# A change to a kernel

A Trainium2 kernel in raw Bass. Each change is traced through the code before it is run; then its result is given, and at the end why.

## The inputs

From the reference program:

~~~python
D_MODEL = 1024
BATCH = 1
SEQ = 128
DEPTH = 1
DEC_BATCH = 1
DEC_SEQ = 1024
PAST_LEN = 128
GRID_W = 64
D_MIX = D_MODEL
D_POOL = D_MIX // 2
POOL_WINDOWS = (2, 4, 8, 16)
POOL_GROUP = D_POOL // len(POOL_WINDOWS)
D_SSM = D_MIX - D_POOL
SSM_P = 16
SSM_G = D_SSM // SSM_P
SSM_N = 64
D_FF = 4 * D_MODEL
EPS = 1e-6
kernel_name = "hybrid_pool_s5_dit_prefix_step"
F32 = jnp.float32
_drawn_inputs = setup_inputs
def setup_inputs(seed: int = 0) -> dict:
    key = jax.random.key(seed)
    ks = iter(jax.random.split(key, 40))
    def nrm(shape, scale):
        return jax.random.normal(next(ks), shape, F32) * scale
    n_idx = jnp.arange(SSM_N, dtype=F32)
    return {
        "x_prompt": nrm((BATCH, SEQ, D_MODEL), 1.0),
        "x_sample": nrm((DEC_BATCH, DEC_SEQ, D_MODEL), 1.0),
        "state_ssm": nrm((DEC_BATCH, DEPTH, 2, SSM_G, SSM_N, 2), 0.3),
        "c": nrm((DEC_BATCH, D_MODEL), 1.0),
        "c_ctx": nrm((D_MODEL,), 1.0),
        "norm_mix": 1.0 + nrm((DEPTH, D_MODEL), 0.02),
        "norm_mlp": 1.0 + nrm((DEPTH, D_MODEL), 0.02),
        "w_ada": nrm((DEPTH, D_MODEL, 6 * D_MODEL), 0.5 * D_MODEL ** -0.5),
        "b_ada": nrm((DEPTH, 6 * D_MODEL), 0.02),
        "w_in": nrm((DEPTH, D_MODEL, D_MIX), D_MODEL ** -0.5),
        "w_out": nrm((DEPTH, D_MIX, D_MODEL), D_MIX ** -0.5),
        "pool_w": nrm((DEPTH, len(POOL_WINDOWS), POOL_GROUP, POOL_GROUP), POOL_GROUP ** -0.5),
        "pool_scale": 1.0 + nrm((DEPTH, D_POOL), 0.1),
        "ssm_a_re": -0.5 + nrm((DEPTH, 2, SSM_G, SSM_N), 0.01),
        "ssm_a_im": math.pi * n_idx + nrm((DEPTH, 2, SSM_G, SSM_N), 0.01),
        "ssm_log_dt": jax.random.uniform(next(ks), (DEPTH, 2, SSM_G), F32,
                                         math.log(1e-3), math.log(1e-1)),
        "ssm_b_re": nrm((DEPTH, 2, SSM_G, SSM_N, SSM_P), (0.5 / SSM_P) ** 0.5),
        "ssm_b_im": nrm((DEPTH, 2, SSM_G, SSM_N, SSM_P), (0.5 / SSM_P) ** 0.5),
        "ssm_c_re": nrm((DEPTH, 2, SSM_G, SSM_P, SSM_N), (0.5 / SSM_N) ** 0.5),
        "ssm_c_im": nrm((DEPTH, 2, SSM_G, SSM_P, SSM_N), (0.5 / SSM_N) ** 0.5),
        "ssm_d": nrm((DEPTH, SSM_G, SSM_P), 1.0),
        "ssm_w_glu": nrm((DEPTH, D_SSM, D_SSM), D_SSM ** -0.5),
        "w_mlp1": nrm((DEPTH, D_MODEL, D_FF), D_MODEL ** -0.5),
        "w_mlp2": nrm((DEPTH, D_FF, D_MODEL), D_FF ** -0.5),
        "norm_out": 1.0 + nrm((D_MODEL,), 0.02),
    }
def setup_inputs(seed=0):
    import zlib
    import numpy as np
    out = dict(_drawn_inputs(seed))
    spreads = {}
    factors = {'state_ssm': 4.738,
     'norm_mix': 3.119,
     'norm_mlp': 6.582,
     'pool_scale': 2.874,
     'ssm_a_re': 4.353,
     'ssm_c_re': 5.579,
     'ssm_c_im': 5.411,
     'norm_out': 2.856}
    for name, (base, spread) in spreads.items():
        noise = np.random.default_rng([zlib.crc32(name.encode()), seed]).standard_normal(out[name].shape)
        drawn = base * np.exp(spread * noise) if base else spread * noise
        out[name] = __import__('jax').numpy.asarray(drawn.astype(out[name].dtype))
    for name, factor in factors.items():
        out[name] = (out[name] * factor).astype(out[name].dtype)
    return out
~~~

## The kernel

This version passes the check below. Parts that the changes do not touch are left out, as marked.

~~~python
import concourse.bass as bass
from concourse import mybir
F32 = mybir.dt.float32
F32R = mybir.dt.float32r
ALU = mybir.AluOpType
ACT = mybir.ActivationFunctionType
P = 128
D = 1024
KB = D // P
LAT, CTX = 1024, 128
T = LAT + CTX
TT = T // P
TG = 384
NG = T // TG
L = 8
CL, CC = LAT // L, CTX // L
CH = CL + CC
G, N, SP = 32, 64, 16
Q = 2 * G
DFF = 4 * D
FC = 256
NFC = DFF // FC
ROWS, GW = 16, 64
# ... lines 24 to 26 left out
PITCH = GW + 8
PADDED = 31 * PITCH + 8
CPAD = CTX + 16
KBYTE = 1024
RESERVED = 16 * KBYTE + 128
def build(nc, x_prompt, x_sample, state_ssm, c, c_ctx, norm_mix, norm_mlp, w_ada, b_ada, w_in, w_out, pool_w,
          pool_scale, ssm_a_re, ssm_a_im, ssm_log_dt, ssm_b_re, ssm_b_im, ssm_c_re, ssm_c_im, ssm_d,
          ssm_w_glu, w_mlp1, w_mlp2, norm_out, inv_count, y_prompt, y_sample, new_state):
    V, S, PE, GP = nc.vector, nc.scalar, nc.tensor, nc.gpsimd
    def at(name, shape, offset, dt=F32):
        return nc.alloc_sbuf_tensor_at(name, list(shape), dt, offset=offset)
    R_X, R_W, R_RAW, R_A, R_U, R_P, R_S, R_C = (RESERVED + k * 512 for k in (0, 144, 208, 240, 304, 340, 376, 395))
    XH = at("x_hi", [P, KB, T], R_X, F32R)
    XL = at("x_lo", [P, KB, T], R_X + 36 * KBYTE, F32R)
# ... lines 41 to 58 stand in the diff
        for x in shape[1:]:
# ... lines 60 to 66 stand in the diff
    SR, SH, C0, NR, DEN, RD = (tiny(n, [Q, N]) for n in ("sine", "half_sine", "cosine", "nom", "den", "rden"))
    M1, M2, M3, M4 = (tiny(f"m{i}", [Q, N]) for i in range(4))
    TAB = tiny("tables", [Q, 4, P])
# ... lines 70 to 77 left out
    PR = at("pow_re", [P, L + 1, Q], R_C + 4096)
    PI = at("pow_im", [P, L + 1, Q], R_C + 6400)
    ID = at("identity", [P, P], R_C + 8704)
# ... lines 81 to 91 stand in the diff
    BIAS2 = [at(f"ada_bias2_{i}", [1, 512], o) for i, o in enumerate((R_X + 70 * KBYTE, R_A, R_A + 30 * KBYTE))]
    C1 = at("c_signed", [P, Q, SP], R_W)
# ... lines 94 to 108 left out
    Y = at("y_chunks", [P, G, CH], R_U)
# ... lines 110 to 123 left out
    HT1 = [at(f"h1_tile{i}", [P, KB, P], o3 + 24 * KBYTE + i * 4 * KBYTE) for i in range(2)]
# ... lines 125 to 129 left out
    BANK = [nc.alloc_psum_tensor(f"bank{i}", [P, 512], F32) for i in range(8)]
    def scratch(name, shape):
        return nc.dram_tensor(name, shape, F32, kind="Internal").ap()
# ... lines 133 to 140 stand in the diff
             "ca", "ca_ready", "sc_p", "sc_r", "sc_h", "cx_h", "gates_w", "bias_even_in", "bias_odd_in", "pw_in",
             "kk_mm", "kk_ready", "loc_in", "yd_w", "yr0", "yr1", "yr2",
# ... lines 143 to 146 left out
    s = type("Sems", (), sem)
# ... lines 148 to 159 stand in the diff
        if w < N_IN:
# ... lines 161 to 163 left out
    in_v = w_in[0].rearrange("(k p) n -> p k n", p=P)
# ... lines 165 to 175 left out
        cols = slice((g + 1) * TG, (g + 2) * TG)
# ... lines 177 to 179 left out
    def turn_banks(t, odd):
        return (BANK[4], BANK[5]) if t % 2 == 0 else (BANK[odd], BANK[odd + 1])
    LAG = 3
# ... lines 183 to 185 left out
    def ctx(buf, lo, hi):
        return buf[:, PADDED + 8 + lo:PADDED + 8 + hi]
# ... lines 188 to 194 stand in the diff
        then(copy(ctx(a_, 0, CTX), POOL[:, gi, LAT:T]))
        first, last = 8 * PITCH + 8, (8 + ROWS - 1) * PITCH + 8 + GW
        for st in range(gi + 1):
            back, ahead = (1, 0) if st == 0 else (1 << (st - 1), 1 << (st - 1))
            ext = w // 2 - (1 << st)
            lo, hi = first - ext, last + ext
# ... lines 201 to 221 left out
    uds = [s.ud_w0, s.ud_w1, s.ud_w2, s.ud_w3]
    @block.sync
    def _(sp):
        def free(n):
            m = n - 4
            if m < 0:
                return
# ... lines 229 to 235 stand in the diff
                sp.wait_ge(s.w_split, N_IN + m - FIRST_GLU + 1)
        def load(n, dst, src):
            free(n)
            sp.dma_start(dst, src).then_inc(raw_in[n % 4], 16)
        def load_ada(n, i):
            part, k = PARTS[i // KB], i % KB
# ... lines 242 to 251 stand in the diff
        for i in range(4):
            load_ada(FIRST_ADA2 + i, N_ADA0 + i)
        for half in range(2):
# ... lines 255 to 258 left out
            for j in range(L):
                dst = U[j * SP:(j + 1) * SP, g0:g0 + 16, :]
# ... lines 261 to 264 left out
        for k, src in enumerate((ssm_c_re, ssm_c_im, ssm_c_re)):
# ... lines 266 to 317 left out
    def _(gp):
# ... lines 319 to 323 left out
        GP.memset(SGN[0:N, :], -1.0).then_inc(s.sgn_ready, 1)
        gp.wait_ge(s.sgn_ready, 1)
        GP.memset(SGN[N:P, :], 1.0).then_inc(s.sgn_ready, 1)
# ... lines 327 to 339 stand in the diff
            for i in range(2):
                GP.memset(PAD[i][:], 0.0).then_inc(s.pad_zero, 1)
                gp.wait_ge(s.pad_zero, 2 * gi + i + 1)
            gp.dma_start(INV[:], inv_count[gi].partition_broadcast(P)).then_inc(s.inv_in, 16)
        gp.wait_ge(s.wbt, 2 * L)
        for gi in range(4):
# ... lines 346 to 390 left out
        with gp.Fori(0, NFC) as ch:
            for i in range(18):
# ... lines 393 to 395 left out
                GP.tensor_tensor(a, a, BT[i % 4][:], ALU.add).then_inc(s.acc, 1)
    @block.scalar
    def _(act):
# ... lines 399 to 414 stand in the diff
        S.activation(SR[:], RT[:], ACT.Sin).then_inc(s.tab_sin, 1)
        S.activation(SH[:], RT[:], ACT.Sin, scale=0.5).then_inc(s.tab_sin, 1)
        def stats(t, src, dump, base):
# ... lines 418 to 440 stand in the diff
                act.wait_ge(s.cx_h, 1)
            elif w < N_IN + 4:
                act.wait_ge(s.mm_act, 84)
            elif w in (N_IN + 6, N_IN + 7):
                act.wait_ge(s.mm_act, A_STRAIGHT)
            else:
# ... lines 447 to 505 stand in the diff
            act.wait_ge(s.mm_act, a + 1)
            src = BANK[a % 4][:, 0:2 * CH].rearrange("p (g c) -> p g c", g=2)
# ... lines 508 to 518 left out
        for b in range(8):
            act.wait_ge(s.c_mm, b + 1)
            src = BANK[6 + b % 2]
            S.activation(C1[:, 8 * b:8 * b + 8, :].rearrange("p q c -> p (q c)"), src[:, 0:P], ACT.Copy, scale=CSG[:])\
             .then_inc(s.c_ready, 1)
# ... lines 524 to 559 stand in the diff
                S.activation(POOL[:, gi, g * TG:(g + 1) * TG], BANK[a % 4][:, 0:TG], ACT.Copy, scale=COL[:, 32 + gi:33 + gi])\
                 .then_inc(s.ev_act, 1)
# ... lines 562 to 590 left out
        for t in range(1, TT + LAG + 1):
            u = t - 1
            if u < TT:
# ... lines 594 to 602 stand in the diff
            if i >= 2:
# ... lines 604 to 607 left out
        def act_chunk(ch, last=False):
# ... lines 609 to 627 left out
    def _(dve):
        count = [0]
        def then(ins):
            count[0] += 1
            ins.then_inc(s.dve, 1)
            dve.wait_ge(s.dve, count[0])
        tt, ts, stt = V.tensor_tensor, V.tensor_scalar, V.scalar_tensor_tensor
        then(V.memset(PR[:, 0, :], 1.0))
        V.memset(PI[:, 0, :], 0.0).then_inc(s.tabs, 1)
        V.memset(EPSB[:], EPS).then_inc(s.tabs, 1)
# ... lines 638 to 644 stand in the diff
        then(ts(KT[:], TH[:], 0.15915494309189535, MAGIC, ALU.mult, ALU.add))
        V.tensor_scalar(KT[:], KT[:], MAGIC, None, ALU.subtract).then_inc(s.tab_th, 1)
# ... lines 647 to 671 left out
        def to_state(d, j0):
            q0 = d * G
            for j in range(j0, j0 + 4):
# ... lines 675 to 683 left out
                dve.wait_ge(s.wbt, d * L + j + 1)
        def normed(t, src, dst, base):
# ... lines 686 to 709 stand in the diff
        then(V.tensor_copy(PI[:, 1, :], tb[:, 1, :]))
# ... lines 711 to 716 left out
        for n in (1, 2, 4):
            br = PR[:, n, :].unsqueeze(1).to_broadcast([P, n, Q])
            bi = PI[:, n, :].unsqueeze(1).to_broadcast([P, n, Q])
            lo, hi = slice(1, n + 1), slice(n + 1, 2 * n + 1)
            then(tt(PR[:, hi, :], PR[:, lo, :], br, ALU.mult))
            then(tt(PT[0][:, 0:n, :], PI[:, lo, :], bi, ALU.mult))
            then(tt(PI[:, hi, :], PR[:, lo, :], bi, ALU.mult))
# ... lines 724 to 730 stand in the diff
        then(tt(TB[:], BY[:], zq(ZS), ALU.mult))
        then(tt(B1[:], B1[:], TB[:], ALU.add))
        then(tt(B2[:], BY[:], zq(ZT), ALU.mult))
# ... lines 734 to 760 stand in the diff
            elif w == 6:
# ... lines 762 to 832 left out
        then(tt(qs[0:N], end[N:P], aqv[N:P], ALU.mult))
# ... lines 834 to 842 stand in the diff
        V.tensor_copy(STO[:], BANK[6][0:Q, 0:P].rearrange("q (r n) -> q n r", r=2)).then_inc(s.fin_ready, 1)
        for g in range(NG):
            cols = slice(g * TG, (g + 1) * TG)
# ... lines 846 to 883 left out
        for t in range(TT + LAG + 1):
# ... lines 885 to 888 left out
            if 0 <= u < TT:
                if u >= 2:
# ... lines 891 to 900 stand in the diff
            dve.wait_ge(s.w_hi, ch * 4 + (w + 1))
            tt(WL[w_slot(w)][:], RAW[n % 4][:], WH[w_slot(w)][:].bitcast(F32), ALU.subtract).then_inc(s.w_split, 1)
        def square(ch, i):
            g, m = i // 2, i % 2
            cols = slice(g * TG, (g + 1) * TG)
# ... lines 906 to 920 left out
        def chunk(ch, last=False):
# ... lines 922 to 942 left out
    def _(pe):
        mm = PE.matmul
        def three(out, stat, mov, first, last):
            (sh_, sl), (mh, ml) = stat, mov
# ... lines 947 to 1011 stand in the diff
                        pe.wait_ge(s.wb_ready, b - 1)
# ... lines 1013 to 1030 left out
        for b in range(8):
            if b == 0:
                pe.wait_ge(s.cs_in, 48)
                pe.wait_ge(s.h_init, 2)
            if b >= 2:
# ... lines 1036 to 1078 stand in the diff
                mm(o[:, 0:112], B1[:, G + g, :], CA[:, G + g, SP:P], start=(i == 0), stop=False, skip_group_check=True)
                mm(o[:, 112:128], B1[:, G + g, :], C1[:, G + g, :], start=False, stop=False, skip_group_check=True)
                mm(o[:, 112:128], B1[:, g, :], C1[:, g, :], start=False, stop=False, skip_group_check=True)
# ... lines 1082 to 1088 stand in the diff
            pe.wait_ge(s.pooled, gi + 1)
            out, src = BANK[a % 4], POOL[:, gi, :]
# ... lines 1091 to 1159 left out
        def hidden(ch, outs):
            for i in outs:
                g, m = i // 2, i % 2
                if i < 4:
                    pe.wait_ge(s.ev_dve, ch * 18 + (B_STRAIGHT - 3 + i))
                else:
                    pe.wait_ge(s.ev_act, ch * 6 + (A_STRAIGHT + i - 3))
                pe.wait_ge(s.h_lo, TT + 3 * (g + 1))
                for k in range(KB):
                    w = w_slot(W1 + k // 4)
                    wh = WH[w][:].rearrange("p (k f) -> p k f", k=4)[:, k % 4, m * P:(m + 1) * P]
                    wl = WL[w][:].rearrange("p (k f) -> p k f", k=4)[:, k % 4, m * P:(m + 1) * P]
                    last = three(BANK[i % 4][:, 0:TG], (wh, wl), (XH[:, k, g * TG:(g + 1) * TG], XL[:, k, g * TG:(g + 1) * TG]),
# ... lines 1173 to 1231 left out
~~~

## The check

Each version is built for the chip and then run in the instruction-level simulator with its race detector on. The run must end, and the outputs must be finite and agree with the reference within bounds. A version can fail by a data race, a semaphore race, a deadlock, NaN or inf, wrong values, a read of memory that it has not written, or a refusal by the build. The simulator fills memory that was never written with NaN and refuses most reads of bytes that still belong to an earlier tile.

## Change 1, to the kernel above

~~~diff
--- before.py
+++ after.py
@@ -41,18 +41,18 @@
     WH = [at(f"w_hi{i}", [P, 1024], R_W + i * 8 * KBYTE, F32R) for i in range(4)]
     WL = [at(f"w_lo{i}", [P, 1024], R_W + i * 8 * KBYTE + 4 * KBYTE, F32R) for i in range(4)]
     RAW = [at(f"raw{i}", [P, 1024], R_RAW + i * 4 * KBYTE) for i in range(4)]
-    XS = [at(f"x_tile{i}", [P, D], R_W + (16 + 4 * i) * KBYTE if i < 2 else R_A + 4 * (i - 1) * KBYTE) for i in range(TT)]
+    XS = [at(f"x_tile{i}", [P, D], R_X + 4 * i * KBYTE) for i in range(TT)]
+    XT = at("x_turned", [P, KB, T], R_X + 36 * KBYTE)
+    WIN = [at(f"w_in_first{i}", [P, 1024], R_W + (16 + 4 * i) * KBYTE) for i in range(2)]
     B2 = at("b_bar_turned", [P, Q, SP], R_W + 24 * KBYTE)
     WB = at("to_state", [P, Q, P], R_A)
-    SQ0 = at("square_dump0", [P, D], R_A)
-    HT0 = [at(f"h_tile{i}", [P, KB, P], R_S + i * 4 * KBYTE) for i in range(2)]
+    SQ0 = at("square_dump0", [P, D], R_P + 8 * KBYTE)
+    BR = at("b_rows", [Q, 3, N * SP], R_A)
     PROJ = [at(f"proj{i}", [P, T], R_U + 9 * KBYTE + i * 4608) for i in range(2)]
     POOL = at("pool_in", [P, 4, T], R_P)
     U = at("u_chunks", [P, G, CH], R_U)
     BX = at("b_re_im", [P, Q, SP], R_P)
     BY = at("b_im_re", [P, Q, SP], R_P + 4 * KBYTE)
-    ROW0 = at("ada_row0", [2, 512], R_P + 8 * KBYTE)
-    BIAS0 = at("ada_bias0", [1, 2048], R_P + 10 * KBYTE)
     small = [R_U]
     def tiny(name, shape):
         n = 4
@@ -60,7 +60,7 @@
             n *= x
         small[0] += (n + 31) // 32 * 32
         return at(name, shape, small[0] - (n + 31) // 32 * 32)
-    VEC = tiny("vector_rows", [36, P])
+    VEC = tiny("vector_rows", [84, P])
     LDT = tiny("log_dt", [Q, 1])
     DT = tiny("dt", [Q, 1])
     AR, AI, EX, TH, KT, RT = (tiny(n, [Q, N]) for n in ("a_re", "a_im", "growth", "angle", "turns", "rest"))
@@ -81,11 +81,11 @@
     AQ = at("a8_im_signed", [P, Q], R_C + 9216)
     FIN = at("ctx_final", [P, Q], R_C + 9472)
     ADA = [at(f"ada_cols{i}", [P, 2, KB], R_C + 9728 + 64 * i) for i in range(4)]
-    COL = at("vector_cols", [P, 36], R_C + 9984)
-    EPSB = at("eps", [P, 1], R_C + 10144)
-    CSG = at("c_sign", [P, 1], R_C + 10176)
-    ONE = at("ones", [1, 2], R_C + 10208)
-    STAT = [at(f"stat{i}", [P, TT], R_C + 10240 + 64 * i) for i in range(3)]
+    COL = at("vector_cols", [P, 84], R_C + 9984)
+    EPSB = at("eps", [P, 1], R_C + 10336)
+    CSG = at("c_sign", [P, 1], R_C + 10368)
+    ONE = at("ones", [1, 2], R_C + 10400)
+    STAT = [at(f"stat{i}", [P, TT], R_C + 10432 + 64 * i) for i in range(3)]
     H = at("states", [P, 2, G, CH], R_X)
     CA = at("from_state", [P, Q, P], R_X + 36 * KBYTE)
     ROW2 = at("ada_row2", [2, 512], R_X + 68 * KBYTE)
@@ -133,8 +133,8 @@
     UD, YD = scratch("u_rows", (512, T)), scratch("ssm_rows", (512, T))
     GD = scratch("gates", (2, 2, D))
     names = ["raw0", "raw1", "raw2", "raw3", "ada_used", "w_hi", "w_split", "mm_act", "mm_dve", "ev_act",
-             "ev_dve", "vec_in", "dtab_in", "b_in", "bias0_in", "xt0", "xt1", "xt2", "xt3", "xt4", "xt5", "xt6", "xt7", "xt8", "id_ready", "id_zero", "sgn_ready",
-             "dve", "pe_small", "col_ready", "silu_done", "ada_mm", "row_ready", "ada_cols",
+             "ev_dve", "vec_in", "dtab_in", "b_in", "br_in", "b_turn", "b_re_out", "b_im_out", "win_in", "xt_a", "xt_d", "h0_aff_a", "h0_aff_d", "h0_hi", "h0_lo", "xt0", "xt1", "xt2", "xt3", "xt4", "xt5", "xt6", "xt7", "xt8", "id_ready", "id_zero", "sgn_ready",
+             "dve", "pe_small", "col_ready", "silu_done", "ada_mm", "row_ready",
              "tab_dt", "tab_e", "tab_th", "tab_sin", "wbt", "wbt_mm", "wb_ready", "sq", "root", "xn", "tr", "aff_d", "aff_a",
              "h_hi", "h_lo", "ud_w0", "ud_w1", "ud_w2", "ud_w3", "u_in0", "u_in1", "st_in",
              "cs_in", "inv_in", "dd_in", "dd_ready", "c_mm", "c_ready", "h0_mm", "h_init", "pad_zero", "pooled",
@@ -148,12 +148,22 @@
     x_in = [s.xt0, s.xt1, s.xt2, s.xt3, s.xt4, s.xt5, s.xt6, s.xt7, s.xt8]
     N_ADA0, N_IN, N_ADA2, N_GLU, N_OUT = 16, 8, 32, 2, 8
     FIRST_IN = N_ADA0
-    FIRST_ADA2 = FIRST_IN + N_IN
+    FIRST_ADA2 = FIRST_IN + N_IN - 2
     FIRST_GLU = FIRST_ADA2 + N_ADA2
     FIRST_OUT = FIRST_GLU + N_GLU
     FIRST_MLP = FIRST_OUT + N_OUT
     raw_in = [s.raw0, s.raw1, s.raw2, s.raw3]
     PARTS = [1, 0, 2, 3, 4, 5]
+    B_ROW = 36
+    IN_ORDER = [(0, 0), (1, 0), (0, 1), (1, 1), (0, 2), (1, 2)] + [(mb, g) for mb in range(2, KB) for g in range(NG)]
+    IN_DONE = [5, 6] + [3 * (mb + 1) for mb in range(2, KB)]
+    AFF0 = [4, 8, 16]
+    def cond_cols(g):
+        return [(0, g * TG, (g + 1) * TG)] if g < 2 else [(0, 2 * TG, LAT), (1, LAT, T)]
+    def b_cols(part):
+        return COL[:, B_ROW + KB * part:B_ROW + KB * (part + 1)]
+    def in_raw(w):
+        return WIN[w][:] if w < 2 else RAW[(FIRST_IN + w - 2) % 4][:]
     def raw_landed(eng, n):
         eng.wait_ge(raw_in[n % 4], 16 * (n // 4 + 1))
     def w_slot(w):
@@ -188,7 +198,7 @@
     def pool_window(dve, tt, then, copy, gi):
         w = 2 << gi
         dve.wait_ge(s.pad_zero, 2 * gi + 2)
-        dve.wait_ge(s.ev_act, 3 * gi + 3)
+        dve.wait_ge(s.ev_act, IN_DONE[gi])
         a_, b_ = PAD
         lat_in = POOL[:, gi, 0:LAT].rearrange("p (r c) -> p r c", c=GW)
         then(copy(grid(a_, 0, ROWS), lat_in))
@@ -229,7 +239,7 @@
             if m < FIRST_IN:
                 sp.wait_ge(s.ada_used, m + 1)
             elif m < FIRST_ADA2:
-                sp.wait_ge(s.w_split, m - FIRST_IN + 1)
+                sp.wait_ge(s.w_split, m - FIRST_IN + 3)
             elif m < FIRST_GLU:
                 sp.wait_ge(s.ada_used, N_ADA0 + m - FIRST_ADA2 + 1)
             else:
@@ -242,10 +252,11 @@
             load(n, RAW[n % 4][:], ada_v[:, k, part * D:(part + 1) * D])
         for i, (v, n) in enumerate(((c[0], 8), (c_ctx, 8), (norm_mix[0], 8), (norm_mlp[0], 8), (pool_scale[0], 4))):
             sp.dma_start(VEC[8 * i:8 * i + n, :], v.rearrange("(k p) -> k p", p=P)).then_inc(s.vec_in, 16)
+        sp.dma_start(VEC[B_ROW:B_ROW + 6 * KB, :], b_ada[0].rearrange("(k p) -> k p", p=P)).then_inc(s.vec_in, 16)
         for i in range(N_ADA0):
             load_ada(i, i)
-        for i in range(N_IN):
-            n = FIRST_IN + i
+        for i in range(2, N_IN):
+            n = FIRST_IN + i - 2
             load(n, RAW[n % 4][:].rearrange("p (k f) -> p k f", k=KB), in_v[:, :, i * P:(i + 1) * P])
         sp.wait_ge(s.wbt, 2 * L)
         sp.dma_start(ST[:].rearrange("q n r -> q (n r)"), state_ssm[0, 0].rearrange("d g n r -> (d g) (n r)")).then_inc(s.st_in, 16)
@@ -327,13 +338,13 @@
         gp.wait_ge(s.sgn_ready, 2)
         GP.memset(ONE[:], 1.0).then_inc(s.sgn_ready, 1)
         for t in range(TT):
-            if t:
-                gp.wait_ge(s.ada_used, t)
             if t < L:
                 gp.dma_start(XS[t][:], xs_v[:, t, :]).then_inc(x_in[t], 16)
             else:
                 for j in range(L):
                     gp.dma_start(XS[t][j * CC:(j + 1) * CC, :], xp_v[j]).then_inc(x_in[t], 16)
+        for w in range(2):
+            gp.dma_start(WIN[w][:].rearrange("p (k f) -> p k f", k=KB), in_v[:, :, w * P:(w + 1) * P]).then_inc(s.win_in, 16)
         def window_setup(gi):
             if gi:
                 gp.wait_ge(s.pooled, gi)
@@ -399,16 +410,17 @@
         act.dma_start(LDT[:], ssm_log_dt[0].rearrange("d g -> (d g)").unsqueeze(1)).then_inc(s.dtab_in, 16)
         act.dma_start(AR[:], ssm_a_re[0].rearrange("d g n -> (d g) n")).then_inc(s.dtab_in, 16)
         act.dma_start(AI[:], ssm_a_im[0].rearrange("d g n -> (d g) n")).then_inc(s.dtab_in, 16)
-        for k in range(2):
-            part = PARTS[k]
-            act.dma_start(BIAS0[:, k * D:(k + 1) * D], b_ada[:, part * D:(part + 1) * D]).then_inc(s.bias0_in, 16)
-        for dst, top, bot in ((BX, ssm_b_re, ssm_b_im), (BY, ssm_b_im, ssm_b_re)):
-            act.dma_start(dst[0:N], top[0].rearrange("d g n p -> n (d g) p")).then_inc(s.b_in, 16)
-            act.dma_start(dst[N:P], bot[0].rearrange("d g n p -> n (d g) p")).then_inc(s.b_in, 16)
+        for k, v in enumerate((ssm_b_re, ssm_b_im, ssm_b_re)):
+            act.dma_start(BR[:, k, :], v[0].rearrange("d g n p -> (d g) (n p)")).then_inc(s.br_in, 16)
         act.wait_ge(s.col_ready, 1)
         S.activation(COL[:, 0:16], COL[:, 0:16], ACT.Silu).then_inc(s.silu_done, 1)
         act.wait_ge(s.dtab_in, 48)
         S.activation(DT[:], LDT[:], ACT.Exp).then_inc(s.tab_dt, 1)
+        for k, (dst, done) in enumerate(((BX, s.b_re_out), (BY, s.b_im_out))):
+            act.wait_ge(s.b_turn, k + 1)
+            for hf in range(2):
+                S.activation(dst[:, :, 8 * hf:8 * hf + 8].rearrange("n q p -> n p q"),
+                             BANK[2 * k + hf][:].rearrange("n (p q) -> n p q", q=Q), ACT.Copy).then_inc(done, 1)
         act.wait_ge(s.tab_th, 1)
         S.activation(EX[:], M1[:], ACT.Exp).then_inc(s.tab_e, 1)
         act.wait_ge(s.tab_th, 2)
@@ -418,23 +430,45 @@
             S.activation(dump, src, ACT.Square, accum_out=STAT[0][:, t:t + 1]).then_inc(s.sq, 1)
             act.wait_ge(s.sq, base + t + 1)
             S.activation(STAT[1][:, t:t + 1], STAT[0][:, t:t + 1], ACT.Sqrt, bias=EPSB[:], scale=1.0 / D).then_inc(s.root, 1)
-        def affine(t, ht, ada, base):
+        def evict(t):
+            act.wait_ge(s.tr, t + 1)
+            S.activation(XT[:, 4:KB, t * P:(t + 1) * P], turn_banks(t, 2)[1][:].rearrange("p (k c) -> p k c", k=4), ACT.Copy)\
+             .then_inc(s.xt_a, 1)
+        def affine0(g):
+            for k in range(4, KB):
+                for cond, lo, hi in cond_cols(g):
+                    S.activation(XT[:, k, lo:hi], XT[:, k, lo:hi], ACT.Identity,
+                                 scale=ADA[0][:, cond, k:k + 1], bias=ADA[1][:, cond, k:k + 1]).then_inc(s.h0_aff_a, 1)
+        def round_hi0(g, hf):
+            if hf == 0:
+                act.wait_ge(s.h0_aff_d, AFF0[g])
+            else:
+                act.wait_ge(s.h0_aff_a, AFF0[g])
+            cols = slice(g * TG, (g + 1) * TG)
+            S.activation(XH[:, 4 * hf:4 * hf + 4, cols], XT[:, 4 * hf:4 * hf + 4, cols], ACT.Copy).then_inc(s.h0_hi, 1)
+        def affine(t):
             cond = 0 if t < L else 1
-            act.wait_ge(s.tr, base + t + 1)
-            if base + t >= 2:
-                act.wait_ge(s.h_lo, base + t - 1)
+            act.wait_ge(s.tr, TT + t + 1)
+            if t >= 2:
+                act.wait_ge(s.h_lo, t - 1)
             for k in range(4, KB):
-                S.activation(ht[t % 2][:, k, :], turn_banks(t, 6 if base else 2)[1][:, (k - 4) * P:(k - 3) * P], ACT.Identity,
-                             scale=ADA[ada][:, cond, k:k + 1], bias=ADA[ada + 1][:, cond, k:k + 1]).then_inc(s.aff_a, 1)
-        def round_hi(t, ht, base):
-            act.wait_ge(s.aff_a, 4 * (base + t + 1))
-            act.wait_ge(s.aff_d, 4 * (base + t + 1))
-            S.activation(XH[:, :, t * P:(t + 1) * P], ht[t % 2][:], ACT.Copy).then_inc(s.h_hi, 1)
+                S.activation(HT1[t % 2][:, k, :], turn_banks(t, 6)[1][:, (k - 4) * P:(k - 3) * P], ACT.Identity,
+                             scale=ADA[2][:, cond, k:k + 1], bias=ADA[3][:, cond, k:k + 1]).then_inc(s.aff_a, 1)
+        def round_hi(t):
+            act.wait_ge(s.aff_a, 4 * (t + 1))
+            act.wait_ge(s.aff_d, 4 * (t + 1))
+            S.activation(XH[:, :, t * P:(t + 1) * P], HT1[t % 2][:], ACT.Copy).then_inc(s.h_hi, 1)
+        def split_in(w):
+            if w < 2:
+                act.wait_ge(s.win_in, 16 * 2)
+            else:
+                raw_landed(act, FIRST_IN + w - 2)
+                act.wait_ge(s.mm_act, IN_DONE[w - 2])
+            S.activation(WH[w % 2][:], in_raw(w), ACT.Copy).then_inc(s.w_hi, 1)
         def split_hi(w, n):
             raw_landed(act, n)
             if w < N_IN:
-                if w >= 2:
-                    act.wait_ge(s.mm_act, 3 * (w - 1))
+                raise ValueError(w)
             elif w == N_IN:
                 act.wait_ge(s.mm_act, 68)
             elif w == N_IN + 1:
@@ -447,59 +481,52 @@
                 act.wait_ge(s.mm_dve, 18 * max((w - N_IN - 4) // 2, 1))
             S.activation(WH[w_slot(w)][:], RAW[n % 4][:], ACT.Copy).then_inc(s.w_hi, 1)
         act.wait_ge(s.tabs, 2)
-        for t in range(TT):
-            act.wait_ge(x_in[t], 16 if t < L else 16 * L)
-            stats(t, XS[t][:], SQ0[:], 0)
-        n_row = 0
-        for part in range(2):
+        for t in range(TT + 2):
+            if t < TT:
+                act.wait_ge(x_in[t], 16 if t < L else 16 * L)
+                stats(t, XS[t][:], SQ0[:], 0)
+            if t >= 2:
+                evict(t - 2)
+        for w in range(2):
+            split_in(w)
+        act.wait_ge(s.ada0, 2)
+        for g in range(NG):
+            affine0(g)
             for hf in range(2):
-                act.wait_ge(s.ada_mm, part + 1)
-                if n_row:
-                    act.wait_ge(s.ada_cols, n_row)
-                S.activation(ROW0[:], BANK[2 * part + hf][0:2, :], ACT.Copy).then_inc(s.row_ready, 1)
-                n_row += 1
-        act.wait_ge(s.ada0, 2)
-        affine(0, HT0, 0, 0)
-        for t in range(TT):
-            if t + 1 < TT:
-                affine(t + 1, HT0, 0, 0)
-            round_hi(t, HT0, 0)
-            if t < 2:
-                split_hi(t, FIRST_IN + t)
+                round_hi0(g, hf)
         uds = [s.ud_w0, s.ud_w1, s.ud_w2, s.ud_w3]
-        a = 0
-        for mb in range(KB):
-            for g in range(NG):
-                act.wait_ge(s.mm_act, a + 1)
-                src = BANK[a % 4][:, 0:TG]
-                if mb < 4:
-                    if a == 0:
-                        act.wait_ge(s.tabs, 4)
-                    dst = POOL[:, mb, :]
-                    dl = dst[:, 0:LAT].rearrange("p (c j) -> p j c", j=L)
-                    if g < 2:
-                        S.activation(dl[:, 3 * g:3 * g + 3, :], src.rearrange("p (j c) -> p j c", c=CL), ACT.Copy).then_inc(s.ev_act, 1)
-                    else:
-                        S.activation(dl[:, 6:8, :], src[:, 0:256].rearrange("p (j c) -> p j c", c=CL), ACT.Copy).then_inc(s.acts, 1)
-                        S.activation(dst[:, LAT:T].rearrange("p (c j) -> p j c", j=L),
-                                     src[:, 256:384].rearrange("p (j c) -> p j c", c=CC), ACT.Copy).then_inc(s.ev_act, 1)
+        for a, (mb, g) in enumerate(IN_ORDER):
+            act.wait_ge(s.mm_act, a + 1)
+            src = BANK[a % 4][:, 0:TG]
+            if mb < 4:
+                if a == 0:
+                    act.wait_ge(s.tabs, 4)
+                dst = POOL[:, mb, :]
+                dl = dst[:, 0:LAT].rearrange("p (c j) -> p j c", j=L)
+                if g < 2:
+                    S.activation(dl[:, 3 * g:3 * g + 3, :], src.rearrange("p (j c) -> p j c", c=CL), ACT.Copy).then_inc(s.ev_act, 1)
                 else:
-                    if mb >= 6:
-                        act.wait_ge(uds[mb - 6], 16)
-                    if a == 12:
-                        act.wait_ge(s.wbt, 2 * L)
-                    S.activation(PROJ[mb % 2][:, g * TG:(g + 1) * TG], src, ACT.Copy).then_inc(s.ev_act, 1)
-                a += 1
-            if mb >= 4:
-                act.wait_ge(s.ev_act, a)
-                act.dma_start(UD[(mb - 4) * P:(mb - 3) * P, :], PROJ[mb % 2][:]).then_inc(uds[mb - 4], 16)
-            if mb == 4:
-                for b in range(16):
-                    act.wait_ge(s.wbt_mm, b + 1)
-                    S.activation(WB[:, 4 * b:4 * b + 4, :].rearrange("p q c -> p (q c)"), BANK[6 + b % 2][:], ACT.Copy)\
-                     .then_inc(s.wb_ready, 1)
-            if mb + 2 < KB:
-                split_hi(mb + 2, FIRST_IN + mb + 2)
+                    S.activation(dl[:, 6:8, :], src[:, 0:256].rearrange("p (j c) -> p j c", c=CL), ACT.Copy).then_inc(s.acts, 1)
+                    S.activation(dst[:, LAT:T].rearrange("p (c j) -> p j c", j=L),
+                                 src[:, 256:384].rearrange("p (j c) -> p j c", c=CC), ACT.Copy).then_inc(s.ev_act, 1)
+            else:
+                if mb >= 6:
+                    act.wait_ge(uds[mb - 6], 16)
+                if a == 12:
+                    act.wait_ge(s.wbt, 2 * L)
+                S.activation(PROJ[mb % 2][:, g * TG:(g + 1) * TG], src, ACT.Copy).then_inc(s.ev_act, 1)
+            if g == NG - 1:
+                if mb >= 4:
+                    act.wait_ge(s.ev_act, a + 1)
+                    act.dma_start(UD[(mb - 4) * P:(mb - 3) * P, :], PROJ[mb % 2][:]).then_inc(uds[mb - 4], 16)
+                if mb == 4:
+                    for b in range(16):
+                        act.wait_ge(s.wbt_mm, b + 1)
+                        S.activation(WB[:, 4 * b:4 * b + 4, :].rearrange("p q c -> p (q c)"), BANK[6 + b % 2][:], ACT.Copy)\
+                         .then_inc(s.wb_ready, 1)
+                if mb + 2 < KB:
+                    split_in(mb + 2)
+        a = len(IN_ORDER)
         act.wait_ge(s.mm_act, 24)
         for b in range(32):
             g0, d = 2 * (b // 2), b % 2
@@ -524,36 +551,33 @@
             S.activation(C2[:, 8 * b:8 * b + 8, :].rearrange("p q c -> p (q c)"), src[:, P:2 * P], ACT.Copy, scale=-1.0)\
              .then_inc(s.c_ready, 1)
         def load_bias(k):
-            if k == 7:
-                act.wait_ge(s.ca_ready, 2 * L)
             act.dma_start(bias_row(k)[:], b_ada[:, 2 * D + 512 * k:2 * D + 512 * (k + 1)])\
                .then_inc(s.bias_odd_in if k % 2 else s.bias_even_in, 16)
-        for k in range(2):
-            load_bias(k)
-        def ada_row(k):
-            part, hf = k // 2, k % 2
-            act.wait_ge(s.ada_mm, 3 + k)
-            if k + 2 < 8:
-                load_bias(k + 2)
-            if k in (1, 2, 7):
-                act.wait_ge(s.gates_w, {1: 16, 2: 32, 7: 48}[k])
+        def gate_row(i, k):
+            act.wait_ge(s.ada_mm, i + 1)
+            if i:
+                act.wait_ge(s.gates_w, 16 * i)
             S.activation(ROW2[:], BANK[4 + k % 2][0:2, :], ACT.Copy).then_inc(s.row_ready, 1)
-            if part in (0, 3):
-                act.wait_ge(s.row_ready, 5 + k)
-                act.dma_start(GD[part // 3, :, hf * 512:hf * 512 + 512], ROW2[:]).then_inc(s.gates_w, 16)
-            else:
-                act.wait_ge(s.ada_cols, 3 + k)
-                cols = BANK[7][:, 64 + 8 * (k % 4):72 + 8 * (k % 4)].rearrange("p (k a) -> p a k", a=2)
-                dst = ADA[3 if part == 1 else 2][:, :, 4 * hf:4 * hf + 4]
-                S.activation(dst, cols, ACT.Copy).then_inc(s.acts, 1)
-        for k in range(6):
-            ada_row(k)
+            act.wait_ge(s.row_ready, i + 1)
+            act.dma_start(GD[k // 6, :, k % 2 * 512:k % 2 * 512 + 512], ROW2[:]).then_inc(s.gates_w, 16)
+        def ada_cols(i, dst):
+            act.wait_ge(s.ada_used, N_ADA0 + (2 + i) * KB)
+            S.activation(dst[:], BANK[4 + i][:, 0:2 * KB].rearrange("p (k a) -> p a k", a=2), ACT.Copy).then_inc(s.acts, 1)
+        load_bias(0)
+        load_bias(1)
+        gate_row(0, 0)
+        load_bias(6)
+        gate_row(1, 1)
+        ada_cols(0, ADA[3])
+        ada_cols(1, ADA[2])
+        act.wait_ge(s.ca_ready, 2 * L)
+        load_bias(7)
         for b in range(16):
             act.wait_ge(s.kk_mm, b + 1)
             S.activation(KK[:, 2 * b:2 * b + 2].rearrange("p g e c -> p (g e c)"), BANK[6 + b % 2][0:SP, 0:480], ACT.Copy)\
              .then_inc(s.kk_ready, 1)
-        for k in range(6, 8):
-            ada_row(k)
+        gate_row(2, 6)
+        gate_row(3, 7)
         for gi in range(4):
             act.wait_ge(s.mm_act, a + NG)
             for g in range(NG):
@@ -594,9 +618,9 @@
                 act.wait_ge(s.acc, B_STRAIGHT - 18 + 2 * (u + 1))
                 stats(u, ACC[:, u, :], SQ1[:], TT)
             if LAG <= t < TT + LAG:
-                affine(t - LAG, HT1, 2, TT)
+                affine(t - LAG)
             if t > LAG:
-                round_hi(t - LAG - 1, HT1, TT)
+                round_hi(t - LAG - 1)
         def w_hi_loop(ch, i, ahead):
             w, n = W1 + i + 4 * ahead, FIRST_MLP + i + 4 * ahead
             act.wait_ge(raw_in[n % 4], ch * 16 + 16 * (n // 4 + 1))
@@ -638,7 +662,7 @@
         then(V.memset(CSG[0:N, :], 1.0))
         then(V.memset(CSG[N:P, :], -1.0))
         dve.wait_ge(s.pe_small, 1)
-        V.tensor_copy(COL[:], BANK[7][:, 0:36]).then_inc(s.col_ready, 1)
+        V.tensor_copy(COL[:], BANK[7][:, 0:84]).then_inc(s.col_ready, 1)
         dve.wait_ge(s.tab_dt, 1)
         then(ts(M1[:], AR[:], DT[:], None, ALU.mult))
         then(ts(TH[:], AI[:], DT[:], None, ALU.mult))
@@ -686,24 +710,46 @@
             dve.wait_ge(s.root, base + t + 1)
             then(V.reciprocal(STAT[2][:, t:t + 1], STAT[1][:, t:t + 1]))
             ts(dst, src, STAT[2][:, t:t + 1], None, ALU.mult).then_inc(s.xn, 1)
-        def affine(t, ht, ada, base):
+        def evict(t):
+            dve.wait_ge(s.tr, t + 1)
+            V.tensor_copy(XT[:, 0:4, t * P:(t + 1) * P], turn_banks(t, 2)[0][:].rearrange("p (k c) -> p k c", k=4)).then_inc(s.xt_d, 1)
+        def affine0(g):
+            for k in range(4):
+                for cond, lo, hi in cond_cols(g):
+                    ts(XT[:, k, lo:hi], XT[:, k, lo:hi], ADA[0][:, cond, k:k + 1], ADA[1][:, cond, k:k + 1],
+                       ALU.mult, ALU.add).then_inc(s.h0_aff_d, 1)
+        def round_lo0(g, hf):
+            dve.wait_ge(s.h0_hi, 2 * g + hf + 1)
+            cols = slice(g * TG, (g + 1) * TG)
+            tt(XL[:, 4 * hf:4 * hf + 4, cols], XT[:, 4 * hf:4 * hf + 4, cols], XH[:, 4 * hf:4 * hf + 4, cols].bitcast(F32),
+               ALU.subtract).then_inc(s.h0_lo, 1)
+        def affine(t):
             cond = 0 if t < L else 1
-            dve.wait_ge(s.tr, base + t + 1)
-            if base + t >= 2:
-                dve.wait_ge(s.h_lo, base + t - 1)
+            dve.wait_ge(s.tr, TT + t + 1)
+            if t >= 2:
+                dve.wait_ge(s.h_lo, t - 1)
             for k in range(4):
-                ts(ht[t % 2][:, k, :], turn_banks(t, 6 if base else 2)[0][:, k * P:(k + 1) * P], ADA[ada][:, cond, k:k + 1],
-                   ADA[ada + 1][:, cond, k:k + 1], ALU.mult, ALU.add).then_inc(s.aff_d, 1)
-        def round_lo(t, ht, base):
-            dve.wait_ge(s.h_hi, base + t + 1)
-            tt(XL[:, :, t * P:(t + 1) * P], ht[t % 2][:], XH[:, :, t * P:(t + 1) * P].bitcast(F32), ALU.subtract).then_inc(s.h_lo, 1)
+                ts(HT1[t % 2][:, k, :], turn_banks(t, 6)[0][:, k * P:(k + 1) * P], ADA[2][:, cond, k:k + 1],
+                   ADA[3][:, cond, k:k + 1], ALU.mult, ALU.add).then_inc(s.aff_d, 1)
+        def round_lo(t):
+            dve.wait_ge(s.h_hi, t + 1)
+            tt(XL[:, :, t * P:(t + 1) * P], HT1[t % 2][:], XH[:, :, t * P:(t + 1) * P].bitcast(F32), ALU.subtract).then_inc(s.h_lo, 1)
+        def split_in(w):
+            dve.wait_ge(s.w_hi, w + 1)
+            tt(WL[w % 2][:], in_raw(w), WH[w % 2][:].bitcast(F32), ALU.subtract).then_inc(s.w_split, 1)
         def split_lo(w, n):
             dve.wait_ge(s.w_hi, w + 1)
             tt(WL[w_slot(w)][:], RAW[n % 4][:], WH[w_slot(w)][:].bitcast(F32), ALU.subtract).then_inc(s.w_split, 1)
-        def ada_scale(dst, cols, norm, hf):
+        def ada_part(dst, cols, part):
+            then(tt(dst[:], cols, b_cols(part).unsqueeze(1).to_broadcast([P, 2, KB]), ALU.add))
+        def ada_scale(dst, norm):
             for cond in range(2):
-                then(stt(dst[:, cond, 4 * hf:4 * hf + 4], cols[:, cond, :], 1.0,
-                         COL[:, norm + 4 * hf:norm + 4 * hf + 4], ALU.add, ALU.mult))
+                then(stt(dst[:, cond, :], dst[:, cond, :], 1.0, COL[:, norm:norm + KB], ALU.add, ALU.mult))
+        for t in range(TT + 1):
+            if t < TT:
+                normed(t, XS[t][:], XS[t][:], 0)
+            if t:
+                evict(t - 1)
         dve.wait_ge(s.pe_small, 2)
         tb = BANK[6][:, 0:4 * Q].rearrange("p (i q) -> p i q", i=4)
         then(V.tensor_copy(PR[:, 1, :], tb[:, 0, :]))
@@ -724,7 +770,8 @@
             then(tt(PT[1][:, 0:n, :], PI[:, lo, :], br, ALU.mult))
             then(tt(PR[:, hi, :], PR[:, hi, :], PT[0][:, 0:n, :], ALU.subtract))
             then(tt(PI[:, hi, :], PI[:, hi, :], PT[1][:, 0:n, :], ALU.add))
-        dve.wait_ge(s.b_in, 64)
+        dve.wait_ge(s.b_re_out, 2)
+        dve.wait_ge(s.b_im_out, 2)
         def zq(z):
             return z[:].unsqueeze(2).to_broadcast([P, Q, SP])
         then(tt(B1[:], BX[:], zq(ZR), ALU.mult))
@@ -734,27 +781,25 @@
         then(tt(TB[:], BX[:], zq(ZU), ALU.mult))
         tt(B2[:], B2[:], TB[:], ALU.add).then_inc(s.tabs, 1)
         dve.wait_ge(s.tabs, 4)
-        for t in range(TT):
-            normed(t, XS[t][:], XS[t][:], 0)
-        dve.wait_ge(s.ada_cols, 4)
-        for k in range(4):
-            cols = BANK[7][:, 64 + 8 * k:72 + 8 * k].rearrange("p (k a) -> p a k", a=2)
-            if k < 2:
-                ada_scale(ADA[0], cols, 16, k)
-            else:
-                V.tensor_copy(ADA[1][:, :, 4 * (k - 2):4 * (k - 2) + 4], cols).then_inc(s.ada0, 1)
+        for w in range(2):
+            split_in(w)
+        dve.wait_ge(s.ada_used, N_ADA0)
+        cols = [BANK[7][:, 96 + 16 * i:112 + 16 * i].rearrange("p (k a) -> p a k", a=2) for i in range(2)]
+        ada_part(ADA[0], cols[0], PARTS[0])
+        ada_part(ADA[1], cols[1], PARTS[1])
+        for cond in range(2):
+            stt(ADA[0][:, cond, :], ADA[0][:, cond, :], 1.0, COL[:, 16:16 + KB], ALU.add, ALU.mult).then_inc(s.ada0, 1)
         dve.wait_ge(s.ada0, 2)
-        affine(0, HT0, 0, 0)
-        for t in range(TT):
-            if t + 1 < TT:
-                affine(t + 1, HT0, 0, 0)
-            round_lo(t, HT0, 0)
-            if t < 2:
-                split_lo(t, FIRST_IN + t)
+        affine0(0)
+        for g in range(NG):
+            if g + 1 < NG:
+                affine0(g + 1)
+            for hf in range(2):
+                round_lo0(g, hf)
         for w in range(2, N_IN):
             if w < 6:
                 to_state((w - 2) // 2, w % 2 * 4)
-            split_lo(w, FIRST_IN + w)
+            split_in(w)
             if w == 5:
                 pool_window(dve, tt, then, V.tensor_copy, 0)
                 pool_window(dve, tt, then, V.tensor_copy, 1)
@@ -834,9 +879,10 @@
         then(tt(qs[N:P], end[0:N], aqv[0:N], ALU.mult))
         then(tt(fin, fin, ps, ALU.add))
         tt(fin, fin, qs, ALU.add).then_inc(s.cx_h, 1)
-        dve.wait_ge(s.acts, 4 + 64 + 4)
-        for cond in range(2):
-            then(stt(ADA[2][:, cond, :], ADA[2][:, cond, :], 1.0, COL[:, 24:32], ALU.add, ALU.mult))
+        dve.wait_ge(s.acts, 4 + 64 + 2)
+        ada_part(ADA[3], ADA[3][:], 3)
+        ada_part(ADA[2], ADA[2][:], 4)
+        ada_scale(ADA[2], 24)
         for w in range(2):
             split_lo(N_IN + w, FIRST_GLU + w)
         dve.wait_ge(s.fin_mm, 1)
@@ -891,10 +937,10 @@
                     dve.wait_ge(s.tr, TT + u - 1)
                 normed(u, ACC[:, u, :], XN[u % 2][:], TT)
             if LAG <= t < TT + LAG:
-                affine(t - LAG, HT1, 2, TT)
+                affine(t - LAG)
             if t > LAG:
-                round_lo(t - LAG - 1, HT1, TT)
-        dve.wait_ge(s.h_lo, 2 * TT)
+                round_lo(t - LAG - 1)
+        dve.wait_ge(s.h_lo, TT)
         dve.wait_ge(s.acc, B_STRAIGHT)
         def lo_loop(ch, i, ahead):
             w, n = W1 + i + 4 * ahead, FIRST_MLP + i + 4 * ahead
@@ -947,65 +993,71 @@
             mm(out, sh_, mh, start=first, stop=False)
             mm(out, sh_, ml, start=False, stop=False)
             return mm(out, sl, mh, start=False, stop=last)
-        pe.wait_ge(s.vec_in, 80)
+        pe.wait_ge(s.vec_in, 96)
         pe.wait_ge(s.id_ready, 1)
-        PE.transpose(BANK[7][:, 0:36], VEC[:], ID[0:36, 0:36]).then_inc(s.pe_small, 1)
-        def ada_unit(n, banks, k):
+        PE.transpose(BANK[7][:, 0:84], VEC[:], ID[0:84, 0:84]).then_inc(s.pe_small, 1)
+        pe.wait_ge(s.br_in, 48)
+        br = BR[:].rearrange("q r (n p) -> q (r n) p", p=SP)
+        for k in range(2):
+            for p in range(SP):
+                last = PE.transpose(BANK[2 * k + p // 8][:, p % 8 * Q:p % 8 * Q + Q], br[:, k * N:k * N + P, p], ID[0:Q, 0:Q])
+            last.then_inc(s.b_turn, 1)
+        def ada_cols(n, out, k, first):
             raw_landed(pe, n)
             cv = COL[:, 0:16].rearrange("p (a k) -> p a k", a=2)[:, :, k]
-            for hf in range(2):
-                last = mm(BANK[banks[hf]][0:2, :], cv, RAW[n % 4][:, hf * 512:hf * 512 + 512], start=(k == 0), stop=False)
+            for c in range(KB):
+                last = mm(out[:, 2 * c:2 * c + 2], RAW[n % 4][:, c * P:(c + 1) * P], cv, start=(first and k == 0 and c == 0), stop=(k == KB - 1),
+                          skip_group_check=True)
             last.then_inc(s.ada_used, 1)
-        pe.wait_ge(s.silu_done, 1)
-        pe.wait_ge(s.bias0_in, 32)
-        pe.wait_ge(s.sgn_ready, 3)
-        for part in range(2):
-            for k in range(KB):
-                ada_unit(part * KB + k, (2 * part, 2 * part + 1), k)
-            for hf in range(2):
-                last = mm(BANK[2 * part + hf][0:2, :], ONE[:], BIAS0[:, part * D + hf * 512:part * D + hf * 512 + 512],
-                          start=False, stop=True)
-            last.then_inc(s.ada_mm, 1)
-            if part == 0:
-                pe.wait_ge(s.tabs, 3)
-                for i in range(4):
-                    last = PE.transpose(BANK[6][:, i * Q:(i + 1) * Q], TAB[:, i, :], ID[0:Q, 0:Q])
-                last.then_inc(s.pe_small, 1)
-        for k in range(4):
-            pe.wait_ge(s.row_ready, k + 1)
-            for i in range(4):
-                last = PE.transpose(BANK[7][:, 64 + 8 * k + 2 * i:66 + 8 * k + 2 * i], ROW0[:, i * P:(i + 1) * P], ID[0:2, 0:2])
-            last.then_inc(s.ada_cols, 1)
         def turn_tile(t, src, base):
             pe.wait_ge(s.xn, base + t + 1)
-            if t >= 2:
-                pe.wait_ge(s.aff_d, 4 * (base + t - 1))
-                pe.wait_ge(s.aff_a, 4 * (base + t - 1))
+            if base == 0:
+                if t == 1:
+                    pe.wait_ge(s.b_im_out, 2)
+                if t >= 2:
+                    pe.wait_ge(s.xt_a, t - 1)
+                    pe.wait_ge(s.xt_d, t - 1)
+            elif t >= 2:
+                pe.wait_ge(s.aff_d, 4 * (t - 1))
+                pe.wait_ge(s.aff_a, 4 * (t - 1))
             for k in range(KB):
                 last = PE.transpose(turn_banks(t, 6 if base else 2)[k // 4][:, (k % 4) * P:(k % 4 + 1) * P], src[:, k * P:(k + 1) * P], ID[:])
             last.then_inc(s.tr, 1)
-        for t in range(TT):
-            turn_tile(t, XS[t], 0)
+        pe.wait_ge(s.silu_done, 1)
+        for k in range(KB):
+            ada_cols(k, BANK[7][:, 96:112], k, True)
+        pe.wait_ge(s.ada_used, KB)
+        pe.wait_ge(s.tabs, 3)
+        for i in range(4):
+            last = PE.transpose(BANK[6][:, i * Q:(i + 1) * Q], TAB[:, i, :], ID[0:Q, 0:Q])
+        last.then_inc(s.pe_small, 1)
+        for k in range(KB):
+            ada_cols(KB + k, BANK[7][:, 112:128], k, False)
+            turn_tile(k, XS[k], 0)
+        turn_tile(TT - 1, XS[TT - 1], 0)
         a = 0
         def bank_free(a):
             if a >= 4:
                 pe.wait_ge(s.ev_act, a - 3)
+            elif a < 2:
+                pe.wait_ge(s.b_re_out, 2)
             else:
-                pe.wait_ge(s.row_ready, a + 1)
-        for mb in range(KB):
-            pe.wait_ge(s.w_split, mb + 1)
+                pe.wait_ge(s.xt_a, TT)
+                pe.wait_ge(s.xt_d, TT)
+        for mb, g in IN_ORDER:
+            if g == 0:
+                pe.wait_ge(s.w_split, mb + 1)
             wh = WH[mb % 2][:].rearrange("p (k f) -> p k f", k=KB)
             wl = WL[mb % 2][:].rearrange("p (k f) -> p k f", k=KB)
-            for g in range(NG):
-                if mb == 0:
-                    pe.wait_ge(s.h_lo, 3 * (g + 1))
-                bank_free(a)
-                for k in range(KB):
-                    last = three(BANK[a % 4][:, 0:TG], (wh[:, k], wl[:, k]),
-                                 (XH[:, k, g * TG:(g + 1) * TG], XL[:, k, g * TG:(g + 1) * TG]), k == 0, k == KB - 1)
-                last.then_inc(s.mm_act, 1)
-                a += 1
-            if mb == 4:
+            bank_free(a)
+            for k in range(KB):
+                if mb == 0 and k % 4 == 0:
+                    pe.wait_ge(s.h0_lo, 2 * g + k // 4 + 1)
+                last = three(BANK[a % 4][:, 0:TG], (wh[:, k], wl[:, k]),
+                             (XH[:, k, g * TG:(g + 1) * TG], XL[:, k, g * TG:(g + 1) * TG]), k == 0, k == KB - 1)
+            last.then_inc(s.mm_act, 1)
+            a += 1
+            if (mb, g) == (4, NG - 1):
                 pe.wait_ge(s.wbt, 16)
                 for b in range(16):
                     if b >= 2:
@@ -1036,43 +1088,31 @@
                 pe.wait_ge(s.c_ready, 2 * (b - 1))
             PE.transpose(BANK[6 + b % 2][:, 0:P], CS[:, b, 0:2, :].rearrange("p k n -> p (k n)"), ID[:])
             PE.transpose(BANK[6 + b % 2][:, P:2 * P], CS[:, b, 1:3, :].rearrange("p k n -> p (k n)"), ID[:]).then_inc(s.c_mm, 1)
-        def ada_part(part):
+        def gate_part(i, part):
             for k in range(KB):
                 n = FIRST_ADA2 + part * KB + k
                 raw_landed(pe, n)
-                if k == 0:
-                    if part:
-                        pe.wait_ge(s.row_ready, 4 + 2 * part)
-                    else:
-                        pe.wait_ge(s.aff_a, 4 * TT)
-                        pe.wait_ge(s.aff_d, 4 * TT)
                 cv = COL[:, 0:16].rearrange("p (a k) -> p a k", a=2)[:, :, k]
                 for hf in range(2):
                     last = mm(BANK[4 + hf][0:2, :], cv, RAW[n % 4][:, hf * 512:hf * 512 + 512], start=(k == 0), stop=False)
                 last.then_inc(s.ada_used, 1)
             for hf in range(2):
-                pe.wait_ge(s.bias_odd_in if hf else s.bias_even_in, 16 * (part + 1))
+                pe.wait_ge(s.bias_odd_in if hf else s.bias_even_in, 16 * (i + 1))
                 mm(BANK[4 + hf][0:2, :], ONE[:], bias_row(2 * part + hf)[:], start=False, stop=True).then_inc(s.ada_mm, 1)
-                if part in (1, 2):
-                    k_ = 2 * part + hf
-                    pe.wait_ge(s.row_ready, 5 + k_)
-                    if k_ == 2:
-                        pe.wait_ge(s.c_ready, 16)
-                    else:
-                        pe.wait_ge(s.acts, 68 + k_ - 2)
-                    for i in range(4):
-                        o = 64 + 8 * (k_ % 4) + 2 * i
-                        last = PE.transpose(BANK[7][:, o:o + 2], ROW2[:, i * P:(i + 1) * P], ID[0:2, 0:2])
-                    last.then_inc(s.ada_cols, 1)
-        for part in range(3):
-            ada_part(part)
+        pe.wait_ge(s.xt_a, TT)
+        pe.wait_ge(s.xt_d, TT)
+        gate_part(0, 0)
+        pe.wait_ge(s.row_ready, 2)
+        for i in range(2):
+            for k in range(KB):
+                ada_cols(FIRST_ADA2 + (1 + i) * KB + k, BANK[4 + i], k, True)
         pe.wait_ge(s.ca_ready, 16)
         pe.wait_ge(s.dd_ready, 1)
         for b in range(16):
             if b >= 2:
                 pe.wait_ge(s.kk_ready, b - 1)
             else:
-                pe.wait_ge(s.acts, 72)
+                pe.wait_ge(s.c_ready, 16)
             for i in range(2):
                 g = 2 * b + i
                 o = BANK[6 + b % 2][0:SP, i * 240:(i + 1) * 240]
@@ -1082,7 +1122,8 @@
                 mm(o[:, 112:128], ID[0:SP, 0:SP], DD[:, g, :], start=False, stop=True, skip_group_check=True)
                 last = mm(o[:, 128:240], B1[:, g, :], CA[:, g, 0:112], start=False, stop=True, skip_group_check=True)
             last.then_inc(s.kk_mm, 1)
-        ada_part(3)
+        pe.wait_ge(s.acts, 4 + 64 + 2)
+        gate_part(1, 3)
         def channel_map(i, a):
             gi, g = i // NG, i % NG
             bank_free(a)
~~~

### Trace

1. The diff, in order.
- Layout: XS to R_X (over XH), new XT at R_X+36 KiB (over XL), WIN at R_W+16 KiB, SQ0 to R_P+8 KiB, BR at R_A. HT0, ROW0 and BIAS0 go.
- VEC and COL grow to 84; EPSB, CSG, ONE and STAT shift.
- Semaphores: `ada_cols` goes; b_turn, b_re_out, xt_a, xt_d, h0_aff_*, h0_hi, h0_lo, win_in, br_in come.
- FIRST_ADA2 drops by 2; IN_ORDER, IN_DONE, AFF0 and helpers are new. Loads on sync, gpsimd and act follow.
- ACT and DVE: evict, affine0, round_hi0, round_lo0, split_in. The old `affine`, `round_hi` and `round_lo` lose `base`.
- PE: b transposes, ada_cols, new order of the input projection, gate_part.

2. Space. COL ends at 9984+336 = 10320, below EPSB at 10336. STAT[2] starts at 10560 and holds 36 bytes, end 10596. R_C = 16512+395·512 = 218752, so the end is 229348 against 229376; padded to 64 bytes it is exactly 229376. The Trainium skill gives 224 KiB active per partition (SBUF), so it likely fits. VEC keeps 512 bytes per partition.

3. The b turn. BR holds re, im, re by three DMAs on br_in, and PE waits 48, the full count. For k=0, p=0 the slice `br[:, 0:128, 0]` is [64,128] and lands in BANK[0][:, 0:64]; for k=1, p=15 it lands in BANK[3][:, 448:512]. ACT waits b_turn 1 then 2, and DVE waits both out-semaphores at 2 before B1. BX has re on top and im below, as before. Do banks 2 and 3 get overwritten early? turn_tile(1) waits `s.b_im_out, 2`, and a=0,1 wait `s.b_re_out, 2`. Closed.

4. Ada columns. Does the one start flag spoil BANK[7]? It clears bits of the whole bank at k=0, c=0 and leaves data; columns 0:84 were already copied, since silu_done follows col_ready. The later columns 98:112 and 112:128 find clear bits and overwrite on first write, then add. The Trainium skill's PSUM page states that behaviour. Nothing else writes BANK[7] before DVE waits ada_used 16. Closed.

5. XS and XT. PE's t=2 reuses banks 4,5 after xt_a and xt_d reach 1; t=8 waits 7. ACT runs stats(t), then evict(t-2); DVE runs normed(t), then evict(t-1). turn_tile(2) needs xt_a 1, given after stats(2), which needs nothing from PE, so no cycle. Does XH overwrite XS while PE reads it? round_hi0 follows ACT's evict(8), which waits tr 9. Closed.

6. ACT affine0 reads XT that ACT's evict wrote, with no wait on xt_a. Is that ordered? The split_in copies come later in ACT's FIFO queue; DVE waits w_hi 1 and 2, then increments ada0, and ACT waits `s.ada0, 2`. The passing pool hand-off, where `acts` is followed by `ev_act` and only ev_act is awaited, rests on the same in-order completion. On the DVE side the many `then` waits come between. No fault is shown.

7. Affine counts: cond_cols gives one piece for g=0,1 and two for g=2, so four k make 4, 4, 8, totals 4, 8, 16, as AFF0. round_lo0 writes XL over XT at identical addresses after h0_hi 2g+hf+1, by which time ACT has finished reading. PE waits h0_lo 2g+1 and 2g+2, up to 6, the total of six increments. Closed.

8. Input projection. IN_ORDER makes mb0 end at a=4, mb1 at a=5, mb2 at a=8: IN_DONE 5, 6, 9. split_in(2) overwrites WH[0] after mm_act 5. RAW: n=16 is w=2, freed at w_split 3, matching `m - FIRST_IN + 3`; n=21 needs w_split 8. pool_window(0) waits ev_act 5, the last piece of mb0. Closed.

9. Second ada part. gate_part(0,0) raises ada_mm to 2 and ada_used to 24; gate_row 0 and 1 raise row_ready to 2, which PE awaits before BANK[4] is reused. ACT's ada_cols wait ada_used 32 and 40. acts reaches 4+64+2 = 70 given the 64 from left-out lines, as the new waits state. bias_row is left out. Loads 6 and 7 make the even and odd counts 32, awaited by gate_part(1,3). No fault is shown.

10. The second use of `affine` and `round_*`. Before, h_lo was incremented 9 times in phase one and 9 in phase two, 18 in all, hence the old `dve.wait_ge(s.h_lo, 2 * TT)`. After the change phase one increments h0_lo instead, and the only printed h_lo increment is in `round_lo(t)`, for t = 0 to 8 in the output phase. DVE's wait becomes `dve.wait_ge(s.h_lo, TT)`, so the total is 9.
The counts inside phase two: affine(t) waits h_lo t-1, up to 7; turn_tile waits aff_d and aff_a 4(t-1), matched; tr stays at TT+t+1 because turn_tile still increments it 18 times; xn likewise. Consistent.

11. Are all readers of h_lo rebased? `hidden` in the PE block stands outside every hunk: `pe.wait_ge(s.h_lo, TT + 3 * (g + 1))`. With i=0, g=0 that is 9+3 = 12. With i=5, g=2 it is 18. The old total of 18 met these; the new total of 9 does not meet even the first. Could a left-out line add increments? The old final wait of 2·TT and the new one of TT both equal the two or one printed round_lo passes, and the name is not touched elsewhere in the diff.

12. Consequence. PE stops in the first hidden(), before the first MLP matmul. The MLP squares on DVE need those matmuls, so they wait on PE; the GpSimd accumulation waits behind them. The raw loads stop once the slots fill. No engine can raise h_lo, since round_lo is finished at t = 8. The engines stay blocked on every schedule.

13. Weighing. Everything up to the MLP closed: the tightest was the XT read after evict in step 6, ordered through w_hi and ada0. The certain fault is the stale threshold of step 11: 12 wanted, 9 possible. A race earlier in the run was not found. The forecast is a hang with PE waiting on h_lo at the start of the MLP.

Verdict before the run: it deadlocks (chance of passing: 3 in 100).

### Result

The version deadlocked.

~~~text
DeadlockException: Deadlock detected!
simulate(): machine quiescent with 40 timeline(s) still parked — deadlock:
  core 0 I-1628: parked on SemWait { wait: SyncWait { sync_type: semaphore, id: 153, ant_name: Some("tr"), wait_mode: sem_ge_imm, wait_value: Some(17), wait_reg: None }, receive_overhead_ns: 4 }
  core 0 I-3258: parked on SemWait { wait: SyncWait { sync_type: semaphore, id: 153, ant_name: Some("tr"), wait_mode: sem_ge_imm, wait_value: Some(17), wait_reg: None }, receive_overhead_ns: 11 }
  core 0 I-6107: parked on SemWait { wait: SyncWait { sync_type: semaphore, id: 157, ant_name: Some("h_lo"), wait_mode: sem_ge_imm, wait_value: Some(12), wait_reg: None }, receive_overhead_ns: 29 }
~~~

## Trying a fix

Step 11 found it: the `h_lo` wait for 12 is `hidden` with `g=0`. Both `tr` waits for 17 fit `affine(7)`, `TT + 7 + 1`, on ACT and DVE, so `hidden` likely precedes `turn_tile(7)`. Only `round_lo(0)` to `round_lo(5)` have then run, giving 6. The wait needs rebasing.

~~~diff
--- before.py
+++ after.py
@@ -1206,5 +1206,5 @@
                 else:
                     pe.wait_ge(s.ev_act, ch * 6 + (A_STRAIGHT + i - 3))
-                pe.wait_ge(s.h_lo, TT + 3 * (g + 1))
+                pe.wait_ge(s.h_lo, 3 * (g + 1))
                 for k in range(KB):
                     w = w_slot(W1 + k // 4)
~~~

The thresholds become 3, 6 and 9, the counts after the three tiles that each column group reads. With six tiles rounded, groups 0 and 1 can proceed, PE can turn tile 7, and `h_lo` can end at 9. The order against the rounding is what the old base of 9 gave. What remains is a fault in the MLP or the final values that the hang hid, or a left-out wait with the old base; no printed line shows either. Chance of passing: 86 in 100.

The patched version passed the check.

The run confirms the stale wait as the only fault that the check showed: with that line rebased, the version passes. It was not run on a chip. The patch cures the fault, since 3, 6 and 9 cover the tiles whose XH and XL each column group reads. It gives up no overlap and no part of the change. That `hidden` precedes `turn_tile(7)` was inferred from the parked waits and marked as likely; the lines that would show it are left out.

## Why change 1 failed

The deciding rule, from the code: a wait above the total of all increments is never met. Before the change, `round_lo(t, HT0, 0)` raised `h_lo` nine times before the second phase began, so a base of `TT` in `hidden` was right, and its top value, 18, was the total.

A chip would hang too: the code holds no increment that could reach 12 (not run).

The trace in hindsight. The forecast before the first run was right. Step 11 decided it. Two statements are false. Step 11, "the name is not touched elsewhere in the diff": the diff also removes PE's `pe.wait_ge(s.h_lo, 3 * (g + 1))` from the input projection and rebases the `affine` waits. Step 12, "round_lo is finished at t = 8": `affine(7)` comes before `round_lo(6)` in its pass of the loop and parks there, so `round_lo(6)` to `round_lo(8)` never ran. The trace took the turns to be complete. The patched version settles, for the simulator, the XT ordering of step 6 and the `acts` and bias counts of step 9, which rested partly on left-out lines.

To carry over. When a change moves one phase's increments from a shared semaphore to a new one, recompute every wait on the old semaphore from the increments that remain and that it must cover, including waits in functions that the diff does not touch.
